# A change to a kernel

A Trainium2 kernel in raw Bass. Each change is traced through the code before it is run; then its result is given, and at the end why.

## The inputs

From the reference program:

~~~python
D_MODEL = 1024
BATCH = 1
SEQ = 256
DEPTH = 2
CHUNK = 64
N_PREV_CHUNKS = 8
BAND = CHUNK * (N_PREV_CHUNKS + 1)
MAX_REL = 128
HEAD_DIM = 64
MIX_WIDTH = D_MODEL
D_SB = MIX_WIDTH // 2
D_CA = MIX_WIDTH - D_SB
H_SB = D_SB // HEAD_DIM
H_CA = D_CA // HEAD_DIM
SB_QBLOCK = 128
D_FF = int(round(8 * D_MODEL / 3 / 256)) * 256
FFN_RESIDUAL = 0.5
ALPHA = (2 * DEPTH) ** 0.25
BETA_INIT = (8 * DEPTH) ** -0.25
LN_EPS = 1e-5
RMS_EPS = 1e-6
kernel_name = "hybrid_stickbreak_chunkattn_macaron_deepnorm"
_drawn_inputs = setup_inputs
def setup_inputs(seed: int = 0) -> dict:
    key = jax.random.key(seed)
    ks = jax.random.split(key, 32)
    f32 = jnp.float32
    L, D, F = DEPTH, D_MODEL, D_FF
    std_d = D ** -0.5
    std_f = F ** -0.5
    def nrm(k, shape, std):
        return jax.random.normal(k, shape, f32) * std
    def gain(k, shape):
        return 1.0 + 0.02 * jax.random.normal(k, shape, f32)
    x = jax.random.normal(ks[0], (BATCH, SEQ, D), f32)
    w_in = jnp.concatenate([
        nrm(ks[1], (L, D, D_SB), std_d),
        nrm(ks[2], (L, D, D_SB), std_d),
        nrm(ks[3], (L, D, D_SB), std_d * BETA_INIT),
        nrm(ks[4], (L, D, D_CA), std_d),
        nrm(ks[5], (L, D, D_CA), std_d),
        nrm(ks[6], (L, D, D_CA), std_d * BETA_INIT),
    ], axis=-1)
    return {
        "x": x,
        "ffn1_w_gate": nrm(ks[7], (L, D, F), std_d),
        "ffn1_w_up": nrm(ks[8], (L, D, F), std_d),
        "ffn1_w_down": nrm(ks[9], (L, F, D), std_f * BETA_INIT),
        "ln1_g": gain(ks[10], (L, D)),
        "ln1_b": 0.02 * jax.random.normal(ks[11], (L, D), f32),
        "w_in": w_in,
        "rel_bias": 0.1 * jax.random.normal(ks[12], (L, H_CA, 2 * MAX_REL + 1), f32),
        "sb_out_g": gain(ks[13], (L, D_SB)),
        "ca_out_g": gain(ks[14], (L, D_CA)),
        "w_out": nrm(ks[15], (L, MIX_WIDTH, D), MIX_WIDTH ** -0.5 * BETA_INIT),
        "ln2_g": gain(ks[16], (L, D)),
        "ln2_b": 0.02 * jax.random.normal(ks[17], (L, D), f32),
        "ffn2_w_gate": nrm(ks[18], (L, D, F), std_d),
        "ffn2_w_up": nrm(ks[19], (L, D, F), std_d),
        "ffn2_w_down": nrm(ks[20], (L, F, D), std_f * BETA_INIT),
        "ln3_g": gain(ks[21], (L, D)),
        "ln3_b": 0.02 * jax.random.normal(ks[22], (L, D), f32),
    }
def setup_inputs(seed=0):
    import zlib
    import numpy as np
    out = dict(_drawn_inputs(seed))
    spreads = {}
    factors = {}
    for name, (base, spread) in spreads.items():
        noise = np.random.default_rng([zlib.crc32(name.encode()), seed]).standard_normal(out[name].shape)
        drawn = base * np.exp(spread * noise) if base else spread * noise
        out[name] = __import__('jax').numpy.asarray(drawn.astype(out[name].dtype))
    for name, factor in factors.items():
        out[name] = (out[name] * factor).astype(out[name].dtype)
    return out
~~~

## The kernel

This version passes the check below. Parts that the changes do not touch are left out, as marked.

~~~python
from contextlib import ExitStack
import numpy as np
import concourse.bass as bass
from concourse import mybir
ALU = mybir.AluOpType
ACT = mybir.ActivationFunctionType
F32 = mybir.dt.float32
F32R = mybir.dt.float32r
I32 = mybir.dt.int32
AX_X = mybir.AxisListType.X
P = 128
D = 1024
T = 256
DEPTH = 2
F = 2816
HD = 64
HEADS = 8
MAX_REL = 128
BAND = 2 * MAX_REL + P
KC = D // P
FP = F // (2 * P)
UW = 2048
LN_EPS = 1e-5
RMS_EPS = 1e-6
ALPHA = float((2 * DEPTH) ** 0.25)
QSCALE = 1.0 / 8.0
NEG = -3.0e38
RSQRT_SEED = float(0x5F3759DF)
FFN_UNITS = 3 * FP
WIN_UNITS = 12
WOUT_UNITS = 4
UNITS = 2 * FFN_UNITS + WIN_UNITS + WOUT_UNITS
ATT0 = FFN_UNITS
FFN_BASE = (0, FFN_UNITS + WIN_UNITS + WOUT_UNITS)
def unit_slots():
    order = [n % 3 for n in range(FFN_UNITS)]
    order += [a % 3 for a in range(WIN_UNITS)] + [1, 0, 2, 1]
    order += [n % 3 for n in range(FFN_UNITS)]
    seen, before = [0, 0, 0], []
    for s in order:
        before.append(seen[s])
        seen[s] += 1
    return order, before, seen
LN_VARIANCE, LN_STEPS = 5, 10
SLOT, FILLED, PER_LAYER = unit_slots()
W_IN = [(kind, part, half) for kind, part in (("q", 0), ("k", 0), ("q", 1), ("k", 1), ("v", 0), ("v", 1))
        for half in range(2)]
SB_BANKS = [(1, (0, 1, 2, 3)), (0, (0, 1)), (0, (2, 3)), (1, (4, 5, 6, 7)), (0, (4, 5)), (0, (6, 7))]
SB_LATER = {1: 0, 2: 0, 4: 3, 5: 3}
CA_BANKS = [(0, (0, 1, 2, 3)), (1, (0, 1)), (1, (2, 3)), (0, (4, 5, 6, 7)), (1, (4, 5)), (1, (6, 7))]
def sb_view(tile, b):
    kb, heads = SB_BANKS[b]
    return tile[:, heads[0]:heads[-1] + 1, T:T + P] if kb else tile[:, heads[0]:heads[-1] + 1, 0:T]
def ca_view(tile, b):
    qb, heads = CA_BANKS[b]
    return tile[:, heads[0]:heads[-1] + 1, P:P + T] if qb else tile[:, heads[0]:heads[-1] + 1, 0:P]
def trunk(nc, x_in, stream, ln_gb, mix_g, rel_band, out):
    ctx = ExitStack()
    with ctx:
        def sb(name, shape, dt=F32):
            return ctx.enter_context(nc.sbuf_tensor(name, shape, dt))
        def sem(name):
            return ctx.enter_context(nc.semaphore(name))
        raw = sb("raw", [P, 3, UW])
        w_hi = sb("w_hi", [P, 3, UW], F32R)
        w_lo = sb("w_lo", [P, 3, UW], F32R)
        xT_hi = sb("xT_hi", [P, KC, T], F32R)
        xT_lo = sb("xT_lo", [P, KC, T], F32R)
        xn = sb("xn", [P, 2, D])
# ... lines 70 to 79 left out
        qT = sb("qT", [P, 8, T])
# ... lines 81 to 93 left out
        se = sb("se", [P, 16])
        rinv = sb("rinv", [P, 16])
        bank = [ctx.enter_context(nc.psum_tensor(f"bank{i}", [P, 512], F32)) for i in range(8)]
        Y = [[bank[4], bank[5]], [bank[6], bank[7]]]
        Z = [bank[2], bank[3]]
        refine = [sg, hf]
        SS = [bank[2], bank[3]]
        O = [[bank[4], bank[5]], [bank[0], bank[1]]]
        raw_ready = [sem(f"raw_ready{s}") for s in range(3)]
        hi_ready = sem("hi_ready")
        lo_ready = sem("lo_ready")
        unit_used = sem("unit_used")
        x_loaded = sem("x_loaded")
        consts = sem("consts")
        kzero = sem("kzero")
        pool_steps = sem("pool_steps")
        dve_steps = sem("dve_steps")
        xn_done = sem("xn_done")
        xa_done = sem("xa_done")
        xt_done = sem("xt_done")
        xhi_done = sem("xhi_done")
        xlo_done = sem("xlo_done")
        y_done = sem("y_done")
# ... lines 117 to 158 left out
        stored = sem("stored")
        def used(l, rel):
            return l * UNITS + (rel + 4)
        def split(l, rel):
            return l * UNITS + (rel + 4)
        def flat(tile):
            return tile[:, :, :].rearrange("p a b -> p (a b)")
        def by_head(psum, heads):
            return psum[:, :].rearrange("p (h s) -> p h s", h=len(heads))
        def it(l, f, j):
            return l * (2 * FP) + (f * FP) + j
        def phase(l, p):
            return l * 3 + p
        block = ctx.enter_context(nc.Block())
        @block.sync
        def _(sp):
            def load(slot, n, back=3):
                sp.wait_ge(lo_ready, n + (4 - back))
                sp.dma_start(raw[:, slot, :], stream[n]).then_inc(raw_ready[slot], 16)
            sp.dma_start(xn[:, :, :], x_in.rearrange("(b p) d -> p b d", p=P)).then_inc(x_loaded, 16)
            sp.sem_inc(lo_ready, 3)
            with sp.Fori(0, DEPTH) as l:
                with sp.Fori(0, (FFN_UNITS + WIN_UNITS) // 3) as i:
                    for s in range(3):
                        load(s, l * UNITS + i * 3 + s)
                for a in range(WOUT_UNITS):
                    rel = ATT0 + WIN_UNITS + a
                    load(SLOT[rel], l * UNITS + rel, back=2 if a == 0 else 3)
                for s in range(3):
                    load(s, l * UNITS + FFN_BASE[1] + s, back=2 if s == 1 else 3)
                with sp.Fori(1, FFN_UNITS // 3) as i:
                    for s in range(3):
                        load(s, l * UNITS + FFN_BASE[1] + i * 3 + s)
            sp.wait_ge(lo_ready, DEPTH * UNITS + 1)
            sp.dma_start(raw[:, 0, :], stream[DEPTH * UNITS - 1]).then_inc(raw_ready[0], 16)
            for tb in range(2):
                sp.wait_ge(xn_done, 4 * 3 * DEPTH - 2 * (1 - tb))
                sp.dma_start(out[tb * P:(tb + 1) * P, :], xn[:, tb, :]).then_inc(stored, 16)
            sp.wait_ge(stored, 32)
        @block.gpsimd
        def _(pool):
            nc.gpsimd.memset(ident, 0.0).then_inc(consts, 1)
            nc.gpsimd.memset(neg_tri, -1.0).then_inc(consts, 1)
            nc.gpsimd.memset(neg_one, -1.0).then_inc(consts, 1)
# ... lines 203 to 205 left out
            nc.gpsimd.memset(head_mean, 0.0).then_inc(consts, 1)
            pool.wait_ge(consts, 7)
            nc.gpsimd.affine_select(out=ident, in_=ident, compare_op=ALU.not_equal, fill=1.0,
                                    base=0, pattern=[[-1, P]], channel_multiplier=1).then_inc(consts, 1)
            nc.gpsimd.affine_select(out=neg_tri, in_=neg_tri, compare_op=ALU.is_ge, fill=0.0,
                                    base=0, pattern=[[-1, P]], channel_multiplier=1).then_inc(consts, 1)
            nc.gpsimd.affine_select(out=flip, in_=flip, compare_op=ALU.not_equal, fill=1.0,
                                    base=1 - P, pattern=[[1, P]], channel_multiplier=1).then_inc(consts, 1)
            pool.wait_ge(consts, 10)
            nc.gpsimd.memset(head_mean[0:HD, 0:HD], 1.0 / HD).then_inc(consts, 1)
            pool.wait_ge(consts, 11)
            nc.gpsimd.memset(head_mean[HD:P, HD:P], 1.0 / HD).then_inc(consts, 1)
            pool.wait_ge(consts, 12)
            nc.gpsimd.memset(kpad[:, :, :], 0.0).then_inc(kzero, 1)
            def load_lnp(n):
                pool.dma_start(lnp[:, :, :], ln_gb[n].partition_broadcast(P)).then_inc(lnp_ready, 16)
            def wait_alone(semaphore, value):
                pool.wait_ge(semaphore, value)
                pool.sem_inc(pool_steps, 1)
            def scale_x(tb):
                nc.gpsimd.tensor_scalar(xa[:, tb, :], xn[:, tb, :], ALPHA, None, ALU.mult).then_inc(xa_done, 1)
            def after_ln(l, p):
                for tb in range(2):
                    wait_alone(xn_done, phase(l, p) * 4 + (2 * tb + 2))
                    scale_x(tb)
            def causal(tiles, b, done):
                view = sb_view(tiles, b)[:, :, 0:P]
                nc.gpsimd.affine_select(out=view, in_=view, compare_op=ALU.is_gt, fill=0.0, base=0,
                                        pattern=[[0, len(SB_BANKS[b][1])], [1, P]],
                                        channel_multiplier=-1).then_inc(done, 1)
            load_lnp(0)
            pool.wait_ge(x_loaded, 16)
            scale_x(0)
            scale_x(1)
            with pool.Fori(0, DEPTH) as l:
                pool.dma_start(mixg[:, :], mix_g[l]).then_inc(att_par, 16)
                src = bass.AP(rel_band.tensor, l * (HEADS * BAND), [[1, P], [BAND, HEADS], [1, T]])
                pool.dma_start(flat(sp_t)[:, 0:HEADS * T].rearrange("p (h s) -> p h s", h=HEADS), src).then_inc(att_par, 16)
                wait_alone(att_par, (l + 1) * 32)
                nc.gpsimd.tensor_scalar(mixg[:, :], mixg[:, :], -0.5, None, ALU.mult).then_inc(gain_ready, 1)
                wait_alone(band_turned, (l + 1) * 4)
                nc.gpsimd.memset(band[0:64, :, 192:256], NEG).then_inc(band_ready, 1)
# ... lines 248 to 253 left out
                    if b > 0:
                        wait_alone(w_done, l * 6 + b)
                        causal(pr_t, b - 1, wm_done)
                after_ln(l, 1)
                load_lnp(l * 3 + 2)
                after_ln(l, 2)
                load_lnp((l + 1) * 3)
        @block.scalar
        def _(act):
            act.sem_inc(unit_used, 3)
            def split_hi(l, rel, slot, filled):
                act.wait_ge(raw_ready[slot], l * (16 * PER_LAYER[slot]) + 16 * (filled + 1))
                act.wait_ge(unit_used, used(l, rel - 3))
                nc.scalar.activation(w_hi[:, slot, :], raw[:, slot, :], ACT.Copy).then_inc(hi_ready, 1)
            def split_hi_at(l, rel):
                if rel == ATT0 + WIN_UNITS:
                    act.wait_ge(unit_used, used(l, rel - 2))
                split_hi(l, rel, SLOT[rel], FILLED[rel])
            def x_hi(count, tbs=(0, 1)):
                for g in [2 * tb + half for tb in tbs for half in range(2)]:
                    tb, half = divmod(g, 2)
                    act.wait_ge(xt_done, count * 4 + (g + 1))
                    nc.scalar.activation(xT_hi[:, 4 * half:4 * half + 4, tb * P:(tb + 1) * P],
                                         bank[g][:, :].rearrange("p (c t) -> p c t", c=4),
                                         ACT.Copy).then_inc(xhi_done, 1)
            def rstd(l, p, tb):
                n = phase(l, p) * 2 + tb
                act.wait_ge(ln_step, n * LN_STEPS + LN_VARIANCE)
                nc.scalar.activation(lt[:, tb, 0:1], mv[:, tb, 1:2], ACT.Ln, bias=eps[:, 0:1]).then_inc(lnv_done, 1)
                act.wait_ge(lnv_done, n + 1)
                nc.scalar.activation(lt[:, tb, 1:2], lt[:, tb, 0:1], ACT.Exp, scale=-0.5).then_inc(rstd_done, 1)
            def after_ln(l, p):
                for tb in range(2):
                    rstd(l, p, tb)
                    x_hi(phase(l, p + 1), (tb,))
            def ffn(l, f):
                base = FFN_BASE[f]
                first = FILLED[base:base + 3]
                def silu(j, rel):
                    act.wait_ge(unit_used, used(l, base + rel))
                    nc.scalar.activation(sg[:, :], bank[0][:, :], ACT.Silu).then_inc(silu_done, 1)
                if f == 1:
                    act.wait_ge(unit_used, used(l, base - 1))
                split_hi(l, base + 1, 1, first[1])
                split_hi(l, base + 2, 2, first[2])
                silu(0, 0)
                split_hi(l, base + 3, 0, first[0] + 1)
                def h_high(j, hi):
                    act.wait_ge(hf_done, it(l, f, j) + 1)
                    nc.scalar.activation(hi[:, :, :], hf[:, :].rearrange("p (c t) -> p c t", c=2),
                                         ACT.Copy).then_inc(hhi_done, 1)
                def step(j):
                    act.wait_ge(unit_used, used(l, base + 3 * j + 1))
                    h_high(j, h_hi)
                    split_hi(l, base + 3 * j + 4, 1, first[1] + 1 + j)
                    split_hi(l, base + 3 * j + 5, 2, first[2] + 1 + j)
                    silu(j + 1, 3 * j + 2)
                with act.Fori(0, FP - 2) as j:
                    step(j)
                    split_hi(l, base + 3 * j + 6, 0, first[0] + 2 + j)
                step(FP - 2)
                h_high(FP - 1, hl_hi)
                split_hi(l, base + FFN_UNITS, 0, first[0] + FP)
                nc.scalar.preload_act_table_set("natural_log_exp_and_others")
            def band_out(l, i):
                act.wait_ge(band_mm, l * 4 + (i + 1))
                nc.scalar.activation(band[:, 2 * i:2 * i + 2, :],
                                     bank[2 + i % 2][:, :].rearrange("p (h s) -> p h s", h=2),
                                     ACT.Copy).then_inc(band_turned, 1)
            def evacuate(l, a):
                kind, part, half = W_IN[a]
                two = bank[a % 2][:, :].rearrange("p (c t) -> p c t", c=2)
                act.wait_ge(unit_used, used(l, ATT0 + a))
                if kind == "q":
                    nc.scalar.activation(qT[:, 4 * part + 2 * half:4 * part + 2 * half + 2, :], two,
                                         ACT.Copy, scale=QSCALE).then_inc(unit_evac, 1)
                elif kind == "k":
                    h0 = 8 * part + 4 * half
                    nc.scalar.activation(kpad[0:64, h0:h0 + 4:2, :], two[0:64], ACT.Copy)
                    nc.scalar.activation(kpad[64:128, h0 + 1:h0 + 4:2, :], two[64:128],
                                         ACT.Copy).then_inc(unit_evac, 1)
                else:
                    c0 = 512 * part + 256 * half
                    nc.scalar.activation(v[:, :, c0:c0 + 256], two, ACT.Copy).then_inc(unit_evac, 1)
            def log_keep(l, b):
                e = ez[:, b % 2, :]
                act.wait_ge(z_done, l * 6 + (b + 1))
                if b >= 2:
                    act.wait_ge(sp_done, l * 6 + (b - 1))
                nc.scalar.activation(e, Z[b % 2][:, :], ACT.Abs).then_inc(az_done, 1)
                act.wait_ge(az_done, l * 6 + (b + 1))
                nc.scalar.activation(e, e, ACT.Exp, scale=-1.0).then_inc(ez_done, 1)
                act.wait_ge(ez_done, l * 6 + (b + 1))
                nc.scalar.activation(e, e, ACT.Ln, bias=1.0).then_inc(lz_done, 1)
            def weights(l, b):
                act.wait_ge(c_done, l * 6 + (b + 1))
                nc.scalar.activation(sb_view(pr_t, b), by_head(Z[b % 2], SB_BANKS[b][1]), ACT.Exp).then_inc(w_done, 1)
            def softmax_exp(l, b):
                qb, heads = CA_BANKS[b]
                act.wait_ge(nm_done, l * 6 + (b + 1))
                for i, h in enumerate(heads):
                    c = 8 * qb + h
                    s = ca_view(sp_t, b)[:, i, :]
                    last = nc.scalar.activation(s, s,
                                                ACT.Exp, bias=nmx[:, c:c + 1], accum_out=se[:, c:c + 1])
                last.then_inc(p_done, 1)
            def square(l, part, i):
                g = l * 4 + (2 * part + i)
                act.wait_ge(o_done, g + 1)
                if part == 1:
                    act.wait_ge(mix_done, g - 1)
                nc.scalar.activation(ez[:, i, :], O[part][i][:, :], ACT.Square).then_inc(sq_done, 1)
            def head_rstd(l, part, i):
                g = l * 4 + (2 * part + i)
                act.wait_ge(ss_done, g + 1)
                nc.scalar.activation(ez[:, i, :], SS[i][:, :], ACT.Ln, bias=eps[:, 1:2]).then_inc(lnr_done, 1)
                act.wait_ge(lnr_done, g + 1)
                nc.scalar.activation(ez[:, i, :], ez[:, i, :], ACT.Exp, scale=-0.5).then_inc(rr_done, 1)
                act.wait_ge(rr_done, g + 1)
                nc.scalar.activation(refine[i][:, :], ez[:, i, :], ACT.Square).then_inc(rsq_done, 1)
            def mixed_hi(l, part):
                act.wait_ge(unit_used, used(l, ATT0 + WIN_UNITS - 1))
                for i in range(2):
                    act.wait_ge(mix_done, l * 4 + (2 * part + i + 1))
                    c = slice(4 * part + 2 * i, 4 * part + 2 * i + 2)
                    nc.scalar.activation(xT_hi[:, c, :], qT[:, c, :], ACT.Copy).then_inc(mhi_done, 1)
            def attention(l):
# ... lines 381 to 411 left out
                mixed_hi(l, 0)
                split_hi_at(l, ATT0 + 13)
                square(l, 1, 0)
                square(l, 1, 1)
                split_hi_at(l, ATT0 + 14)
                head_rstd(l, 1, 0)
                head_rstd(l, 1, 1)
                split_hi_at(l, ATT0 + 15)
                mixed_hi(l, 1)
                split_hi_at(l, ATT0 + 16)
            split_hi(0, 0, 0, 0)
            x_hi(0)
            act.wait_ge(consts, 12)
            with act.Fori(0, DEPTH) as l:
                ffn(l, 0)
                rstd(l, 0, 0)
                x_hi(phase(l, 1), (0,))
                band_out(l, 0)
                band_out(l, 1)
                rstd(l, 0, 1)
                band_out(l, 2)
# ... lines 433 to 435 left out
                after_ln(l, 1)
                ffn(l, 1)
                after_ln(l, 2)
        @block.vector
        def _(dve):
            def split_lo(l, rel, slot):
                dve.wait_ge(hi_ready, l * UNITS + (rel + 1))
                nc.vector.tensor_tensor(w_lo[:, slot, :], raw[:, slot, :], w_hi[:, slot, :].bitcast(F32),
                                        ALU.subtract).then_inc(lo_ready, 1)
            def x_lo(count):
                for g in range(4):
                    tb, half = divmod(g, 2)
                    dve.wait_ge(xhi_done, count * 4 + (g + 1))
                    part = slice(4 * half, 4 * half + 4), slice(tb * P, (tb + 1) * P)
                    nc.vector.tensor_tensor(xT_lo[:, part[0], part[1]],
                                            bank[g][:, :].rearrange("p (c t) -> p c t", c=4),
                                            xT_hi[:, part[0], part[1]].bitcast(F32),
                                            ALU.subtract).then_inc(xlo_done, 1)
            def layer_norm(l, p):
                scale = 1.0 if p == 1 else 0.5
                dve.wait_ge(lnp_ready, phase(l, p) * 16 + 16)
                for tb in range(2):
                    n = phase(l, p) * 2 + tb
                    k = [0]
                    def done(ins):
                        k[0] += 1
                        ins.then_inc(ln_step, 1)
                    def after(count):
                        dve.wait_ge(ln_step, n * LN_STEPS + count)
                    halves = [slice(512 * half, 512 * half + 512) for half in range(2)]
                    dve.wait_ge(xa_done, n + 1)
                    for half, cols in enumerate(halves):
                        dve.wait_ge(y_done, n * 2 + (half + 1))
                        done(nc.vector.scalar_tensor_tensor(out=xn[:, tb, cols], in0=Y[tb][half][:, :],
                                                            scalar=scale, in1=xa[:, tb, cols],
                                                            op0=ALU.mult, op1=ALU.add))
                        after(k[0])
                        done(nc.vector.bn_stats(stats[:, tb, half, :], xn[:, tb, cols]))
                    after(k[0])
                    dve.sem_inc(dve_steps, 1)
                    done(nc.vector.bn_aggr(mv[:, tb, :], stats[:, tb, :, :].rearrange("p a b -> p (a b)")))
                    assert k[0] == LN_VARIANCE
                    after(k[0])
                    for cols in halves:
                        done(nc.vector.scalar_tensor_tensor(out=xn[:, tb, cols], in0=xn[:, tb, cols],
                                                            scalar=mv[:, tb, 0:1], in1=lnp[:, 0, cols],
                                                            op0=ALU.subtract, op1=ALU.mult))
                    done(nc.vector.tensor_scalar(lt[:, tb, 2:3], mv[:, tb, 1:2], LN_EPS, -0.5, ALU.add,
                                                 ALU.mult))
                    after(k[0])
                    dve.wait_ge(rstd_done, n + 1)
                    y = lt[:, tb, 1:2]
                    done(nc.vector.tensor_scalar(lt[:, tb, 3:4], y, y, lt[:, tb, 2:3], ALU.mult, ALU.mult))
                    after(k[0])
                    done(nc.vector.tensor_scalar(lt[:, tb, 4:5], lt[:, tb, 3:4], 1.5, y, ALU.add, ALU.mult))
                    assert k[0] == LN_STEPS
                    after(k[0])
                    for cols in halves:
                        nc.vector.scalar_tensor_tensor(out=xn[:, tb, cols], in0=xn[:, tb, cols],
                                                       scalar=lt[:, tb, 4:5], in1=lnp[:, 1, cols],
                                                       op0=ALU.mult, op1=ALU.add).then_inc(xn_done, 1)
            def ffn(l, f):
                base = FFN_BASE[f]
                def gated(step, rel, first=False):
                    if not first:
                        dve.wait_ge(hlo_done, step)
                    dve.wait_ge(silu_done, step + 1)
                    dve.wait_ge(unit_used, used(l, base + rel))
                    nc.vector.tensor_tensor(hf[:, :], sg[:, :], bank[1][:, :], ALU.mult).then_inc(hf_done, 1)
                def h_low(step, hi, lo):
                    dve.wait_ge(hhi_done, step + 1)
                    nc.vector.tensor_tensor(lo[:, :, :], hf[:, :].rearrange("p (c t) -> p c t", c=2),
                                            hi[:, :, :].bitcast(F32), ALU.subtract).then_inc(hlo_done, 1)
                split_lo(l, base + 1, 1)
                split_lo(l, base + 2, 2)
                gated(it(l, f, 0), 1, first=True)
                split_lo(l, base + 3, 0)
                def step(j):
                    h_low(it(l, f, j), h_hi, h_lo)
                    split_lo(l, base + 3 * j + 4, 1)
                    split_lo(l, base + 3 * j + 5, 2)
                    gated(it(l, f, j) + 1, 3 * j + 3)
                with dve.Fori(0, FP - 2) as j:
                    step(j)
                    split_lo(l, base + 3 * j + 6, 0)
                step(FP - 2)
                h_low(it(l, f, FP - 1), hl_hi, hl_lo)
                split_lo(l, base + FFN_UNITS, 0)
            def split_lo_at(l, rel):
                split_lo(l, rel, SLOT[rel])
            def softplus(l, b):
                dve.wait_ge(lz_done, l * 6 + (b + 1))
                nc.vector.scalar_tensor_tensor(out=sb_view(sp_t, b), in0=by_head(Z[b % 2], SB_BANKS[b][1]),
                                               scalar=0.0, in1=by_head(ez[:, b % 2, :], SB_BANKS[b][1]),
                                               op0=ALU.max, op1=ALU.add).then_inc(sp_done, 1)
            def scores(l, b):
                qb, heads = CA_BANKS[b]
                n, m = len(heads), 512 // len(heads)
                s = ca_view(sp_t, b)
                c = slice(8 * qb + heads[0], 8 * qb + heads[0] + n)
                dve.wait_ge(t_done, l * 6 + (b + 1))
                nc.vector.tensor_tensor(s, by_head(bank[6], heads),
                                        band[:, heads[0]:heads[0] + n, T - m:T], ALU.add).then_inc(sa_done, 1)
                dve.wait_ge(sa_done, l * 6 + (b + 1))
                nc.vector.tensor_reduce(mx[:, c], s, AX_X, ALU.max).then_inc(mx_done, 1)
                dve.wait_ge(mx_done, l * 6 + (b + 1))
                nc.vector.tensor_scalar(nmx[:, c], mx[:, c], -1.0, None, ALU.mult).then_inc(nm_done, 1)
            def normalise(l, b):
                qb, heads = CA_BANKS[b]
                c = slice(8 * qb + heads[0], 8 * qb + heads[-1] + 1)
                s = ca_view(sp_t, b)
                dve.wait_ge(p_done, l * 6 + (b + 1))
                nc.vector.reciprocal(rinv[:, c], se[:, c]).then_inc(rinv_done, 1)
                dve.wait_ge(rinv_done, l * 6 + (b + 1))
                r = rinv[:, c].unsqueeze(2).to_broadcast([P, len(heads), 512 // len(heads)])
                nc.vector.tensor_tensor(s, s, r, ALU.mult).then_inc(pn_done, 1)
            def turned(l, b):
                dve.wait_ge(x_done, l * 6 + (b + 1))
                nc.vector.tensor_copy(ca_view(sp_t, b), by_head(bank[7], CA_BANKS[b][1])).then_inc(pt_done, 1)
            def mix(l, part, i):
                g = l * 4 + (2 * part + i)
                y2, y = refine[i][:, :], ez[:, i, :]
                if part == 0 and i == 0:
                    dve.wait_ge(gain_ready, l + 1)
                dve.wait_ge(rsq_done, g + 1)
                nc.vector.scalar_tensor_tensor(out=y2, in0=SS[i][:, :], scalar=RMS_EPS, in1=y2,
                                               op0=ALU.add, op1=ALU.mult).then_inc(newton, 1)
                dve.wait_ge(newton, 2 * g + 1)
                nc.vector.scalar_tensor_tensor(out=y, in0=y2, scalar=-3.0, in1=y,
                                               op0=ALU.add, op1=ALU.mult).then_inc(newton, 1)
                dve.wait_ge(newton, 2 * g + 2)
                for k in range(2):
                    c = 4 * part + 2 * i + k
                    last = nc.vector.scalar_tensor_tensor(
                        out=qT[:, c, :], in0=O[part][i][:, k * T:(k + 1) * T], scalar=mixg[:, c:c + 1],
                        in1=ez[:, i, k * T:(k + 1) * T], op0=ALU.mult, op1=ALU.mult)
                last.then_inc(mix_done, 1)
            def mixed_lo(l, part):
                for i in range(2):
                    dve.wait_ge(mhi_done, l * 4 + (2 * part + i + 1))
                    c = slice(4 * part + 2 * i, 4 * part + 2 * i + 2)
                    nc.vector.tensor_tensor(xT_lo[:, c, :], qT[:, c, :], xT_hi[:, c, :].bitcast(F32),
                                            ALU.subtract).then_inc(mlo_done, 1)
            def attention(l):
                for rel in range(1, 6):
                    split_lo_at(l, ATT0 + rel)
                softplus(l, 0)
                split_lo_at(l, ATT0 + 6)
                dve.wait_ge(band_ready, l + 1)
                for b in range(5):
                    if b == 4:
# ... lines 587 to 609 left out
                turned(l, 5)
                split_lo_at(l, ATT0 + 12)
                mixed_lo(l, 0)
                split_lo_at(l, ATT0 + 13)
                split_lo_at(l, ATT0 + 14)
                mix(l, 1, 0)
                mix(l, 1, 1)
                mixed_lo(l, 1)
                split_lo_at(l, ATT0 + 15)
                split_lo_at(l, ATT0 + 16)
            split_lo(0, 0, 0)
            x_lo(0)
            with dve.Fori(0, DEPTH) as l:
                ffn(l, 0)
                layer_norm(l, 0)
                x_lo(phase(l, 1))
                attention(l)
                layer_norm(l, 1)
                x_lo(phase(l, 2))
                ffn(l, 1)
                layer_norm(l, 2)
                x_lo(phase(l, 3))
        @block.tensor
        def _(pe):
            def three(o, w, x, start, stop):
                nc.tensor.matmul(o, w[0], x[0], start=start, stop=False)
                nc.tensor.matmul(o, w[0], x[1], start=False, stop=False)
                return nc.tensor.matmul(o, w[1], x[0], start=False, stop=stop)
            def columns(l, rel, slot, out_bank, halves=(0, 1)):
                pe.wait_ge(lo_ready, split(l, rel))
                for c in halves:
                    for kc in range(KC):
                        w = slice(kc * 256 + c * P, kc * 256 + (c + 1) * P)
                        last = three(out_bank[:, c * T:(c + 1) * T], (w_hi[:, slot, w], w_lo[:, slot, w]),
                                     (xT_hi[:, kc, :], xT_lo[:, kc, :]), kc == 0, kc == KC - 1)
                if halves[-1] == 1:
                    last.then_inc(unit_used, 1)
            def rows(l, rel, slot, out_bank, halves=(0, 1)):
                pe.wait_ge(lo_ready, split(l, rel))
                for tb in halves:
                    for kc in range(KC):
                        w = slice(kc * 256, (kc + 1) * 256)
                        t = slice(tb * P, (tb + 1) * P)
                        last = three(out_bank[:, tb * 256:(tb + 1) * 256], (xT_hi[:, kc, t], xT_lo[:, kc, t]),
                                     (w_hi[:, slot, w], w_lo[:, slot, w]), kc == 0, kc == KC - 1)
                if halves[-1] == 1:
                    last.then_inc(unit_used, 1)
            def down(slot, hi, lo, c0, tbs, start=False, stop=False, halves=(0, 1)):
                for tb in tbs:
                    for half in halves:
                        for c in range(2):
                            w = slice(c * D + half * 512, c * D + half * 512 + 512)
                            t = slice(tb * P, (tb + 1) * P)
                            last = three(Y[tb][half][:, :], (hi[:, c0 + c, t], lo[:, c0 + c, t]),
                                         (w_hi[:, slot, w], w_lo[:, slot, w]),
                                         start and c == 0, stop and c == 1)
                return last
            def turn_x(tb, count=None, band_turned_by=None):
                if band_turned_by is not None:
                    pe.wait_ge(band_turned, band_turned_by)
                for half in range(2):
                    if count is not None:
                        pe.wait_ge(xn_done, (count - 1) * 4 + (2 * tb + half + 1))
                    for q in range(4):
                        c = (4 * half + q) * P
                        last = nc.tensor.transpose(bank[2 * tb + half][:, q * P:(q + 1) * P],
                                                   xn[:, tb, c:c + P], ident)
                    last.then_inc(xt_done, 1)
            def turn_band(l):
                pe.wait_ge(att_par, (l + 1) * 32)
                for i in range(4):
                    if i >= 2:
                        pe.wait_ge(band_turned, l * 4 + (i - 1))
                    nc.tensor.matmul(bank[2 + i % 2][:, :], flip, flat(sp_t)[:, i * 512:(i + 1) * 512], start=True,
                                     stop=True).then_inc(band_mm, 1)
            def keep_warm(count):
                for i in range(count):
                    nc.tensor.matmul(bank[3][:, :], ident, flat(table)[:, 0:512],
                                     start=True, stop=True)
            def first_columns(l, rel, count):
                pe.wait_ge(lo_ready, split(l, rel))
                for kh in range(2):
                    pe.wait_ge(xlo_done, count * 4 + (3 + kh))
                    for c in range(2):
                        for kc in range(4 * kh, 4 * kh + 4):
                            w = slice(kc * 256 + c * P, kc * 256 + (c + 1) * P)
                            o = bank[0][:, c * T:(c + 1) * T]
                            plain(o, w_hi[:, 0, w], xT_hi[:, kc, :], start=kc == 0 and c == 0)
                            plain(o, w_hi[:, 0, w], xT_lo[:, kc, :])
                            last = plain(o, w_lo[:, 0, w], xT_hi[:, kc, :], stop=kc == KC - 1)
                last.then_inc(unit_used, 1)
            def plain(o, w, x, start=False, stop=False):
                return nc.tensor.matmul(o, w, x, start=start, stop=stop, skip_group_check=True)
            def last_used(n, units):
                pe.wait_ge(y_done, n * 4 + 4)
                pe.sem_inc(unit_used, units)
            def ffn(l, f, count):
                base = FFN_BASE[f]
                first_columns(l, base, count)
                columns(l, base + 1, 1, bank[1])
                def gate_up(j):
                    pe.wait_ge(silu_done, it(l, f, j) + 1)
                    columns(l, base + 3 * j + 2, 2, bank[0])
                    pe.wait_ge(hf_done, it(l, f, j) + 1)
                    columns(l, base + 3 * j + 3, 0, bank[1])
                def step(j, start):
                    gate_up(j)
                    pe.wait_ge(hlo_done, it(l, f, j) + 1)
                    pe.wait_ge(lo_ready, split(l, base + 3 * j + 4))
                    down(1, h_hi, h_lo, 0, (0, 1), start=start).then_inc(unit_used, 1)
                step(0, True)
                with pe.Fori(1, FP - 2) as j:
                    step(j, False)
                gate_up(FP - 2)
                pe.wait_ge(hlo_done, it(l, f, FP - 1))
                pe.wait_ge(lo_ready, split(l, base + FFN_UNITS - 2))
                for tb in range(2):
                    last = down(1, h_hi, h_lo, 0, (tb,))
                    if tb == 1:
                        last.then_inc(unit_used, 1)
                    if tb == 0:
                        pe.wait_ge(hlo_done, it(l, f, FP))
                        pe.wait_ge(lo_ready, split(l, base + FFN_UNITS - 1))
                    for half in range(2):
                        down(2, hl_hi, hl_lo, 0, (tb,), stop=True, halves=(half,)).then_inc(y_done, 1)
                last_used(phase(l, 2 * f), 1)
# ... lines 736 to 746 left out
            def sb_sums(l, b):
                kb, heads = SB_BANKS[b]
                z = Z[b % 2]
                pe.wait_ge(spm_done, l * 6 + (b + 1))
                last = plain(z[:, :], neg_tri, sb_view(sp_t, b), stop=kb == 1)
                if kb == 0:
                    last = plain(by_head(z, heads)[:, :, P:T], neg_one, sp_t[:, heads[0]:heads[-1] + 1, T:T + P],
                                 stop=True)
                last.then_inc(c_done, 1)
# ... lines 756 to 770 left out
            def head_means(l, part):
                for i in range(2):
                    pe.wait_ge(sq_done, l * 4 + (2 * part + i + 1))
                    plain(SS[i][:, :], head_mean, ez[:, i, :], start=True, stop=True).then_inc(ss_done, 1)
# ... lines 775 to 785 left out
            def ca_turn(l, b):
                pe.wait_ge(pn_done, l * 6 + (b + 1))
                if b > 0:
                    pe.wait_ge(pt_done, l * 6 + b)
                n = 512 // len(CA_BANKS[b][1]) // P
                for q in range(4):
                    c = (q % n) * P
                    last = nc.tensor.transpose(bank[7][:, q * P:(q + 1) * P],
                                               ca_view(sp_t, b)[:, q // n, c:c + P], ident)
                last.then_inc(x_done, 1)
            def w_in(l, a, halves=(0, 1)):
                if a >= 2 and halves[0] == 0:
                    pe.wait_ge(unit_evac, l * WIN_UNITS + (a - 1))
                f = rows if W_IN[a][0] == "v" else columns
                f(l, ATT0 + a, SLOT[ATT0 + a], bank[a % 2], halves)
            def attention(l):
# ... lines 802 to 841 left out
                for i in range(2):
                    pe.wait_ge(mlo_done, l * 4 + (i + 1))
                    pe.wait_ge(lo_ready, split(l, rels[i]))
                    for tb in range(2):
                        last = down(SLOT[rels[i]], xT_hi, xT_lo, 2 * i, (tb,), start=i == 0)
                        if tb == 1:
                            last.then_inc(unit_used, 1)
                        elif i == 0:
                            head_means(l, 1)
                for tb in range(2):
                    for i in (2, 3):
                        if tb == 0:
                            pe.wait_ge(mlo_done, l * 4 + (i + 1))
                            pe.wait_ge(lo_ready, split(l, rels[i]))
                        for half in range(2):
                            last = down(SLOT[rels[i]], xT_hi, xT_lo, 2 * i, (tb,), stop=i == 3, halves=(half,))
                            if i == 3:
                                last.then_inc(y_done, 1)
                last_used(phase(l, 1), 2)
            pe.wait_ge(consts, 12)
            pe.wait_ge(x_loaded, 16)
            turn_x(0)
            turn_x(1)
            with pe.Fori(0, DEPTH) as l:
                ffn(l, 0, phase(l, 0))
                turn_x(0, phase(l, 1))
                turn_band(l)
                turn_x(1, phase(l, 1), (l + 1) * 4)
                attention(l)
                turn_x(0, phase(l, 2))
                keep_warm(5)
                turn_x(1, phase(l, 2))
# ... lines 874 to 877 left out
_ARGS = ["x", "ffn1_w_gate", "ffn1_w_up", "ffn1_w_down", "ln1_g", "ln1_b", "w_in", "rel_bias", "sb_out_g",
         "ca_out_g", "w_out", "ln2_g", "ln2_b", "ffn2_w_gate", "ffn2_w_up", "ffn2_w_down", "ln3_g", "ln3_b"]
def column_units(w):
    k, n = w.shape
    return w.reshape(k // P, P, n // 256, 256).transpose(2, 1, 0, 3).reshape(n // 256, P, UW)
def row_units(w):
    return w.reshape(w.shape[0] // 256, 2, P, D).transpose(0, 2, 1, 3).reshape(-1, P, UW)
def weight_stream(ins):
    units = []
    for l in range(DEPTH):
        for f in ("ffn1", "ffn2"):
            g, u = (column_units(ins[f"{f}_w_{k}"][l]) for k in ("gate", "up"))
            d = row_units(ins[f"{f}_w_down"][l])
            units += [g[0], u[0]]
            for j in range(FP - 1):
                units += [g[j + 1], u[j + 1], d[j]]
            units.append(d[FP - 1])
            if f == "ffn1":
                w = column_units(ins["w_in"][l])
                units += [w[6 * part + 2 * "qkv".index(kind) + half] for kind, part, half in W_IN]
                units += list(row_units(ins["w_out"][l]))
    return np.stack(units)
def kernel(**inputs):
    import concourse.bacc as bacc
    from concourse.bass_utils import run_bass_kernel_spmd
    ins = {k: np.asarray(inputs[k]) for k in _ARGS}
    ln = np.stack([np.stack([ins[f"ln{i}_{k}"] for k in "gb"], 1) for i in (1, 2, 3)], 1)
    ln = ln.reshape(DEPTH * 3, 2, D)
    ln = np.concatenate([ln, ln[:1]])
    mix = np.concatenate([ins["sb_out_g"], ins["ca_out_g"]], 1).reshape(DEPTH, KC, P).transpose(0, 2, 1)
    flipped = ins["rel_bias"][:, :, ::-1]
    rel = np.concatenate([np.repeat(flipped[:, :, :1], P - 1, axis=2), flipped], 2)
    arrays = {
        "x": ins["x"].reshape(T, D),
        "stream": weight_stream(ins),
        "ln_gb": ln,
        "mix_g": mix,
        "rel_band": rel,
    }
    arrays = {k: np.ascontiguousarray(a) for k, a in arrays.items()}
    nc = bacc.Bacc("TRN2", target_bir_lowering=False, num_devices=1)
    args = [nc.dram_tensor(k, a.shape, F32, kind="ExternalInput").ap() for k, a in arrays.items()]
    out = nc.dram_tensor("out", (T, D), F32, kind="ExternalOutput").ap()
# ... lines 921 to 924 left out
~~~

## The check

Each version is built for the chip and then run in the instruction-level simulator with its race detector on. The run must end, and the outputs must be finite and agree with the reference within bounds. A version can fail by a data race, a semaphore race, a deadlock, NaN or inf, wrong values, a read of memory that it has not written, or a refusal by the build. The simulator fills memory that was never written with NaN and refuses most reads of bytes that still belong to an earlier tile.

## Change 1, to the kernel above

~~~diff
--- before.py
+++ after.py
@@ -54,7 +54,7 @@
 def ca_view(tile, b):
     qb, heads = CA_BANKS[b]
     return tile[:, heads[0]:heads[-1] + 1, P:P + T] if qb else tile[:, heads[0]:heads[-1] + 1, 0:P]
-def trunk(nc, x_in, stream, ln_gb, mix_g, rel_band, out):
+def trunk(nc, x_in, xT_in, stream, ln_gb, mix_g, rel_band, out):
     ctx = ExitStack()
     with ctx:
         def sb(name, shape, dt=F32):
@@ -104,6 +104,9 @@
         lo_ready = sem("lo_ready")
         unit_used = sem("unit_used")
         x_loaded = sem("x_loaded")
+        xT_loaded = [sem(f"xT_loaded{half}") for half in range(2)]
+        first_hi = sem("first_hi")
+        first_lo = sem("first_lo")
         consts = sem("consts")
         kzero = sem("kzero")
         pool_steps = sem("pool_steps")
@@ -169,13 +172,20 @@
             return l * (2 * FP) + (f * FP) + j
         def phase(l, p):
             return l * 3 + p
+        HALVES = [slice(0, UW // 2), slice(UW // 2, UW)]
+        def load_parts(slot):
+            return HALVES if slot == 0 else [slice(0, UW)]
+        def loaded(l, slot, filled):
+            per = 16 * len(load_parts(slot))
+            return l * (per * PER_LAYER[slot]) + per * filled
         block = ctx.enter_context(nc.Block())
         @block.sync
         def _(sp):
             def load(slot, n, back=3):
                 sp.wait_ge(lo_ready, n + (4 - back))
-                sp.dma_start(raw[:, slot, :], stream[n]).then_inc(raw_ready[slot], 16)
-            sp.dma_start(xn[:, :, :], x_in.rearrange("(b p) d -> p b d", p=P)).then_inc(x_loaded, 16)
+                for c in load_parts(slot):
+                    sp.dma_start(raw[:, slot, c], stream[n][:, c]).then_inc(raw_ready[slot], 16)
+            sp.dma_start(qT[:, 0:4, :], xT_in[:, 0:4, :]).then_inc(xT_loaded[0], 16)
             sp.sem_inc(lo_ready, 3)
             with sp.Fori(0, DEPTH) as l:
                 with sp.Fori(0, (FFN_UNITS + WIN_UNITS) // 3) as i:
@@ -190,7 +200,8 @@
                     for s in range(3):
                         load(s, l * UNITS + FFN_BASE[1] + i * 3 + s)
             sp.wait_ge(lo_ready, DEPTH * UNITS + 1)
-            sp.dma_start(raw[:, 0, :], stream[DEPTH * UNITS - 1]).then_inc(raw_ready[0], 16)
+            for c in load_parts(0):
+                sp.dma_start(raw[:, 0, c], stream[DEPTH * UNITS - 1][:, c]).then_inc(raw_ready[0], 16)
             for tb in range(2):
                 sp.wait_ge(xn_done, 4 * 3 * DEPTH - 2 * (1 - tb))
                 sp.dma_start(out[tb * P:(tb + 1) * P, :], xn[:, tb, :]).then_inc(stored, 16)
@@ -234,6 +245,8 @@
                                         pattern=[[0, len(SB_BANKS[b][1])], [1, P]],
                                         channel_multiplier=-1).then_inc(done, 1)
             load_lnp(0)
+            pool.wait_ge(raw_ready[2], 16)
+            pool.dma_start(xn[:, :, :], x_in.rearrange("(b p) d -> p b d", p=P)).then_inc(x_loaded, 16)
             pool.wait_ge(x_loaded, 16)
             scale_x(0)
             scale_x(1)
@@ -260,11 +273,17 @@
                 load_lnp((l + 1) * 3)
         @block.scalar
         def _(act):
+            act.dma_start(qT[:, 4:8, :], xT_in[:, 4:8, :]).then_inc(xT_loaded[1], 16)
             act.sem_inc(unit_used, 3)
             def split_hi(l, rel, slot, filled):
-                act.wait_ge(raw_ready[slot], l * (16 * PER_LAYER[slot]) + 16 * (filled + 1))
+                act.wait_ge(raw_ready[slot], loaded(l, slot, filled + 1))
                 act.wait_ge(unit_used, used(l, rel - 3))
                 nc.scalar.activation(w_hi[:, slot, :], raw[:, slot, :], ACT.Copy).then_inc(hi_ready, 1)
+            def split_first_hi(l, rel, filled):
+                act.wait_ge(unit_used, used(l, rel - 3))
+                for c, done in zip(HALVES, (first_hi, hi_ready)):
+                    act.wait_ge(raw_ready[0], loaded(l, 0, filled) + (32 if done is hi_ready else 16))
+                    nc.scalar.activation(w_hi[:, 0, c], raw[:, 0, c], ACT.Copy).then_inc(done, 1)
             def split_hi_at(l, rel):
                 if rel == ATT0 + WIN_UNITS:
                     act.wait_ge(unit_used, used(l, rel - 2))
@@ -272,7 +291,7 @@
             def x_hi(count, tbs=(0, 1)):
                 for g in [2 * tb + half for tb in tbs for half in range(2)]:
                     tb, half = divmod(g, 2)
-                    act.wait_ge(xt_done, count * 4 + (g + 1))
+                    act.wait_ge(xt_done, (count - 1) * 4 + (g + 1))
                     nc.scalar.activation(xT_hi[:, 4 * half:4 * half + 4, tb * P:(tb + 1) * P],
                                          bank[g][:, :].rearrange("p (c t) -> p c t", c=4),
                                          ACT.Copy).then_inc(xhi_done, 1)
@@ -313,7 +332,7 @@
                     split_hi(l, base + 3 * j + 6, 0, first[0] + 2 + j)
                 step(FP - 2)
                 h_high(FP - 1, hl_hi)
-                split_hi(l, base + FFN_UNITS, 0, first[0] + FP)
+                split_first_hi(l, base + FFN_UNITS, first[0] + FP)
                 nc.scalar.preload_act_table_set("natural_log_exp_and_others")
             def band_out(l, i):
                 act.wait_ge(band_mm, l * 4 + (i + 1))
@@ -418,9 +437,13 @@
                 head_rstd(l, 1, 1)
                 split_hi_at(l, ATT0 + 15)
                 mixed_hi(l, 1)
-                split_hi_at(l, ATT0 + 16)
-            split_hi(0, 0, 0, 0)
-            x_hi(0)
+                split_first_hi(l, FFN_BASE[1], FILLED[FFN_BASE[1]])
+            for half, c in enumerate(HALVES):
+                part = slice(4 * half, 4 * half + 4)
+                act.wait_ge(xT_loaded[half], 16)
+                nc.scalar.activation(xT_hi[:, part, :], qT[:, part, :], ACT.Copy).then_inc(xhi_done, (3, 1)[half])
+                act.wait_ge(raw_ready[0], 16 * (half + 1))
+                nc.scalar.activation(w_hi[:, 0, c], raw[:, 0, c], ACT.Copy).then_inc((first_hi, hi_ready)[half], 1)
             act.wait_ge(consts, 12)
             with act.Fori(0, DEPTH) as l:
                 ffn(l, 0)
@@ -442,6 +465,15 @@
                 dve.wait_ge(hi_ready, l * UNITS + (rel + 1))
                 nc.vector.tensor_tensor(w_lo[:, slot, :], raw[:, slot, :], w_hi[:, slot, :].bitcast(F32),
                                         ALU.subtract).then_inc(lo_ready, 1)
+            def split_half_lo(half):
+                c = HALVES[half]
+                nc.vector.tensor_tensor(w_lo[:, 0, c], raw[:, 0, c], w_hi[:, 0, c].bitcast(F32),
+                                        ALU.subtract).then_inc((first_lo, lo_ready)[half], 1)
+            def split_first_lo(l, p, rel):
+                dve.wait_ge(first_hi, phase(l, p) + 1)
+                split_half_lo(0)
+                dve.wait_ge(hi_ready, l * UNITS + (rel + 1))
+                split_half_lo(1)
             def x_lo(count):
                 for g in range(4):
                     tb, half = divmod(g, 2)
@@ -520,7 +552,7 @@
                     split_lo(l, base + 3 * j + 6, 0)
                 step(FP - 2)
                 h_low(it(l, f, FP - 1), hl_hi, hl_lo)
-                split_lo(l, base + FFN_UNITS, 0)
+                split_first_lo(l, 2 * f + 1, base + FFN_UNITS)
             def split_lo_at(l, rel):
                 split_lo(l, rel, SLOT[rel])
             def softplus(l, b):
@@ -616,9 +648,14 @@
                 mix(l, 1, 1)
                 mixed_lo(l, 1)
                 split_lo_at(l, ATT0 + 15)
-                split_lo_at(l, ATT0 + 16)
-            split_lo(0, 0, 0)
-            x_lo(0)
+                split_first_lo(l, 2, FFN_BASE[1])
+            for half in range(2):
+                part = slice(4 * half, 4 * half + 4)
+                dve.wait_ge(xhi_done, (3, 4)[half])
+                nc.vector.tensor_tensor(xT_lo[:, part, :], qT[:, part, :], xT_hi[:, part, :].bitcast(F32),
+                                        ALU.subtract).then_inc(xlo_done, (3, 1)[half])
+                dve.wait_ge((first_hi, hi_ready)[half], 1)
+                split_half_lo(half)
             with dve.Fori(0, DEPTH) as l:
                 ffn(l, 0)
                 layer_norm(l, 0)
@@ -664,12 +701,11 @@
                                          (w_hi[:, slot, w], w_lo[:, slot, w]),
                                          start and c == 0, stop and c == 1)
                 return last
-            def turn_x(tb, count=None, band_turned_by=None):
+            def turn_x(tb, count, band_turned_by=None):
                 if band_turned_by is not None:
                     pe.wait_ge(band_turned, band_turned_by)
                 for half in range(2):
-                    if count is not None:
-                        pe.wait_ge(xn_done, (count - 1) * 4 + (2 * tb + half + 1))
+                    pe.wait_ge(xn_done, (count - 1) * 4 + (2 * tb + half + 1))
                     for q in range(4):
                         c = (4 * half + q) * P
                         last = nc.tensor.transpose(bank[2 * tb + half][:, q * P:(q + 1) * P],
@@ -687,8 +723,11 @@
                     nc.tensor.matmul(bank[3][:, :], ident, flat(table)[:, 0:512],
                                      start=True, stop=True)
             def first_columns(l, rel, count):
-                pe.wait_ge(lo_ready, split(l, rel))
                 for kh in range(2):
+                    if kh == 0:
+                        pe.wait_ge(first_lo, count + 1)
+                    else:
+                        pe.wait_ge(lo_ready, split(l, rel))
                     pe.wait_ge(xlo_done, count * 4 + (3 + kh))
                     for c in range(2):
                         for kc in range(4 * kh, 4 * kh + 4):
@@ -859,9 +898,6 @@
                                 last.then_inc(y_done, 1)
                 last_used(phase(l, 1), 2)
             pe.wait_ge(consts, 12)
-            pe.wait_ge(x_loaded, 16)
-            turn_x(0)
-            turn_x(1)
             with pe.Fori(0, DEPTH) as l:
                 ffn(l, 0, phase(l, 0))
                 turn_x(0, phase(l, 1))
@@ -907,8 +943,10 @@
     mix = np.concatenate([ins["sb_out_g"], ins["ca_out_g"]], 1).reshape(DEPTH, KC, P).transpose(0, 2, 1)
     flipped = ins["rel_bias"][:, :, ::-1]
     rel = np.concatenate([np.repeat(flipped[:, :, :1], P - 1, axis=2), flipped], 2)
+    x = ins["x"].reshape(T, D)
     arrays = {
-        "x": ins["x"].reshape(T, D),
+        "x": x,
+        "xT": x.reshape(T, KC, P).transpose(2, 1, 0),
         "stream": weight_stream(ins),
         "ln_gb": ln,
         "mix_g": mix,
~~~

### Trace

1. Diff hunks in order.
- `trunk` gains `xT_in`.
- New semaphores `xT_loaded[2]`, `first_hi`, `first_lo`.
- `HALVES`, `load_parts`, `loaded`: a slot 0 fill becomes two DMAs of 1024 columns each, 32 counts in total.
- SP: `load` loops over the parts. `x_in` leaves SP, and `xT_in[:, 0:4]` goes into `qT`. The final dummy load is split too.
- Pool: after `raw_ready[2]` reaches 16, it loads `xn`.
- ACT: DMA of the other half of `qT`; `split_first_hi`; `x_hi` uses `count - 1`; a new prologue.
- DVE: `split_half_lo`, `split_first_lo`, a new prologue.
- PE: `turn_x` loses its optional count, `first_columns` waits per half, and the prologue transposes go.
- Host: array `xT`.

2. Shapes of the new input. `x.reshape(T, KC, P).transpose(2, 1, 0)` is [128, 8, 256], with element [p, c, t] = x[t, 128c + p]. `qT` is [P, 8, T] in F32. The old path put the transpose of `xn[:, tb, c*128:...]` into `xT_hi[:, c, tb*P:...]`, which is the same layout. The dictionary order x, xT, stream matches the signature. The call itself is in the left-out part of `kernel`.

3. Prologue counts. ACT raises `xhi_done` by 3 and then 1, and DVE waits for 3 and then 4. DVE raises `xlo_done` by 3 and 1, and `first_columns` with count 0 waits for 3 and 4. Later, `x_lo(1)` waits for 4 + g + 1, so the total of 4 per phase is kept. The Trainium skill speaks of compute semaphores going up by 1. Does `then_inc(xhi_done, 3)` on an activation get refused? No printed line shows a builder refusal, so this stays a small open risk.

4. `xt_done`. PE made four increments in the old prologue; they are gone. The first `turn_x` is for phase 1, and `x_hi(1, ...)` now waits for 0 + g + 1. The two shift together.

5. Removed waits. PE's `x_loaded` wait went with `turn_x(0)` and `turn_x(1)`. Later readers of `xn` wait on `xn_done`. DVE first writes `xn` in `layer_norm` after `xa_done`, which Pool raises after `x_loaded`. Hence the late `xn` load is ordered before its users.

Pool's wait on `raw_ready[2]` for 16: unit 2 is loaded once SP passes `lo_ready >= 3`, which `sp.sem_inc(lo_ready, 3)` meets. The next slot 2 DMA, n = 5, needs `lo_ready >= 6`, so unit 2 was split and its 16 had fully arrived. Only the first DMA can meet this wait, and no cycle arises.

6. `qT` as a staging buffer. `evacuate` writes it after `unit_used` for a w_in unit. Those units follow `first_columns`, which waited for `xlo_done` 4, so DVE's reads of `qT` are over. The two DMAs have separate semaphores, `xT_loaded[0]` and `[1]`, so each wait names one DMA.

7. `first_hi` and `first_lo` counts. Prologue: 1. End of ffn 0 at l = 0: `split_first_lo(0, 1, 33)` waits for 2. End of attention: phase 2, waits for 3. End of ffn 1: phase 3, waits for 4. PE's `first_columns` waits for count + 1: 1 for ffn 0, 3 for ffn 1, 4 for layer 1's ffn 0. All agree. Unit 33 (a w_in unit, slot 0) goes through `first_columns` too: its first half waits for `first_lo` at 2, and its second half for `lo_ready`, which only the second half of the split raises.

8. `loaded` arithmetic. FP = 11, FFN_UNITS = 33, UNITS = 82. Slot 0 fills: 11 + 4 + 1 + 11 = 27 per layer. `loaded(l, 0, f)` = 864l + 32f. For unit 33, FILLED is 11; the two waits are 352 + 16 and 352 + 32. For unit 49, FILLED is 16: 512 + 16 and 512 + 32. For rel 82, filled is 16 + 11 = 27, giving 864, the next layer's base. The dummy at the end also gets two DMAs. Whole-slot `split_hi` on slot 0 waits for `loaded(l, 0, filled + 1)`, both parts. The totals are right.

9. Reuse of `raw` slot 0. `load(0, 3)` needs `lo_ready >= 4`: initial 3 plus the second-half split of unit 0. So ACT and DVE are both done with unit 0 before its bytes are overwritten. Between fills the semaphore is quiescent.

10. Within one fill, though, two DMAs are in flight on one semaphore. SP runs

`for c in load_parts(slot): sp.dma_start(raw[:, slot, c], stream[n][:, c]).then_inc(raw_ready[slot], 16)`

with no wait between them. ACT's prologue waits

`act.wait_ge(raw_ready[0], 16 * (half + 1))`

and at half = 0 reads `raw[:, 0, 0:1024]` at value 16. Can 16 be reached without the first DMA being complete? Each transfer is a [128, 1024] tile, so k = 16 engines, each adding 1 when its own share lands. The Trainium skill's DMA page states that completion is not FIFO per issuing engine, and that with two DMAs in flight on one semaphore a wait for 16(k + 1) can pass before DMA k has landed, because the next one's early completions fill the count.

11. By numbers: first-half counts 10 of 16, second-half counts 6 of 16, sum 16. ACT starts with six engines' shares of the first half missing. Could some other wait cover it? Ahead of that activation stand only `xT_loaded[0]` and the activation on `qT`; neither concerns `raw`. The same engine's ring does not fix it across the 16 engines.

12. The same shape recurs in `split_first_hi`: `loaded(l, 0, filled) + 16` for the first half, with `act.wait_ge(unit_used, used(l, rel - 3))` saying nothing of the DMA. So units 33, 49 and 82 repeat it. In the kernel before the change, `raw_ready` is one semaphore per slot with a single DMA in flight on each. `att_par` and `stored` carry two DMAs but are waited on only for the full 32. A wait at a partial value with two DMAs outstanding is new.

13. Engine order of the split halves of `w_hi`: the unit's earlier matmul readers are covered by `used(l, rel - 3)` before the first half. In the prologue nothing has read `w_hi`. That closes it.

14. Ranking. Counts, layouts, `qT` staging and the late `xn` load hold. The one clear fault is the half-fill wait on `raw_ready[0]`, which increments of either DMA can meet; it appears at the very first unit. Seen as data, it is also an unordered read of `raw`, but the ambiguous wait is its cause and is what would be met first. A pass would need the simulator to count same-queue DMAs as completing in order. The forecast is a semaphore race.

Verdict before the run: it fails with a semaphore race (chance of passing: 21 in 100).

### Result

The version failed with a semaphore race.

~~~text
SemaphoreRace: Activation (I-395) waits for semaphore $100 raw_ready0 >= 16, which can be met by SP (I-77) (incremented it to 16) and also by SP (I-82) (incremented it to 32): on hardware the wait may pass after either.
~~~

## Trying a fix

Steps 10 to 12 found this: the SemaphoreRace on raw_ready0 is the ACT wait for 16, with SP's I-77 and I-82 as the two half loads. Each half needs its own semaphore, also in `split_first_hi`, and whole-slot waits need both.

~~~diff
--- before.py
+++ after.py
@@ -101,4 +101,5 @@
         O = [[bank[4], bank[5]], [bank[0], bank[1]]]
         raw_ready = [sem(f"raw_ready{s}") for s in range(3)]
+        raw_half = sem("raw_half")
         hi_ready = sem("hi_ready")
         lo_ready = sem("lo_ready")
@@ -175,8 +176,9 @@
         HALVES = [slice(0, UW // 2), slice(UW // 2, UW)]
         def load_parts(slot):
-            return HALVES if slot == 0 else [slice(0, UW)]
+            if slot == 0:
+                return list(zip(HALVES, (raw_half, raw_ready[0])))
+            return [(slice(0, UW), raw_ready[slot])]
         def loaded(l, slot, filled):
-            per = 16 * len(load_parts(slot))
-            return l * (per * PER_LAYER[slot]) + per * filled
+            return l * (16 * PER_LAYER[slot]) + 16 * filled
         block = ctx.enter_context(nc.Block())
         @block.sync
@@ -184,6 +186,6 @@
             def load(slot, n, back=3):
                 sp.wait_ge(lo_ready, n + (4 - back))
-                for c in load_parts(slot):
-                    sp.dma_start(raw[:, slot, c], stream[n][:, c]).then_inc(raw_ready[slot], 16)
+                for c, ready in load_parts(slot):
+                    sp.dma_start(raw[:, slot, c], stream[n][:, c]).then_inc(ready, 16)
             sp.dma_start(qT[:, 0:4, :], xT_in[:, 0:4, :]).then_inc(xT_loaded[0], 16)
             sp.sem_inc(lo_ready, 3)
@@ -201,6 +203,6 @@
                         load(s, l * UNITS + FFN_BASE[1] + i * 3 + s)
             sp.wait_ge(lo_ready, DEPTH * UNITS + 1)
-            for c in load_parts(0):
-                sp.dma_start(raw[:, 0, c], stream[DEPTH * UNITS - 1][:, c]).then_inc(raw_ready[0], 16)
+            for c, ready in load_parts(0):
+                sp.dma_start(raw[:, 0, c], stream[DEPTH * UNITS - 1][:, c]).then_inc(ready, 16)
             for tb in range(2):
                 sp.wait_ge(xn_done, 4 * 3 * DEPTH - 2 * (1 - tb))
@@ -277,11 +279,12 @@
             act.sem_inc(unit_used, 3)
             def split_hi(l, rel, slot, filled):
-                act.wait_ge(raw_ready[slot], loaded(l, slot, filled + 1))
+                for _, ready in load_parts(slot):
+                    act.wait_ge(ready, loaded(l, slot, filled + 1))
                 act.wait_ge(unit_used, used(l, rel - 3))
                 nc.scalar.activation(w_hi[:, slot, :], raw[:, slot, :], ACT.Copy).then_inc(hi_ready, 1)
             def split_first_hi(l, rel, filled):
                 act.wait_ge(unit_used, used(l, rel - 3))
-                for c, done in zip(HALVES, (first_hi, hi_ready)):
-                    act.wait_ge(raw_ready[0], loaded(l, 0, filled) + (32 if done is hi_ready else 16))
+                for (c, ready), done in zip(load_parts(0), (first_hi, hi_ready)):
+                    act.wait_ge(ready, loaded(l, 0, filled + 1))
                     nc.scalar.activation(w_hi[:, 0, c], raw[:, 0, c], ACT.Copy).then_inc(done, 1)
             def split_hi_at(l, rel):
@@ -439,9 +442,9 @@
                 mixed_hi(l, 1)
                 split_first_hi(l, FFN_BASE[1], FILLED[FFN_BASE[1]])
-            for half, c in enumerate(HALVES):
+            for half, (c, ready) in enumerate(load_parts(0)):
                 part = slice(4 * half, 4 * half + 4)
                 act.wait_ge(xT_loaded[half], 16)
                 nc.scalar.activation(xT_hi[:, part, :], qT[:, part, :], ACT.Copy).then_inc(xhi_done, (3, 1)[half])
-                act.wait_ge(raw_ready[0], 16 * (half + 1))
+                act.wait_ge(ready, 16)
                 nc.scalar.activation(w_hi[:, 0, c], raw[:, 0, c], ACT.Copy).then_inc((first_hi, hi_ready)[half], 1)
             act.wait_ge(consts, 12)
~~~

Each semaphore of slot 0 now has one DMA in flight: the next fill waits on `lo_ready`, which follows ACT's waits on both halves. Every fill adds 16 to each, so 27 fills per layer and the closing dummy load still match `loaded`. One semaphore is added. The remaining risk is a fault hidden until now, in the new `qT` staging, `first_lo` or the left-out lines; the printed counts for these agree, so a pass is likely. Chance of passing: 82 in 100.

The patched version passed the check.

The pass bears out that separate semaphores for the two halves end the race, and that the counts in `loaded` still fit. The patch cures the fault: each half keeps its own wait, so the first half can still be split while the second loads, and nothing of the change is given up. The edits to `split_first_hi` and to the closing dummy load were not tested alone, and the patched version was not run on a chip.

## Why change 1 failed

The deciding rule is on the Trainium skill's DMA page: a DMA's 16 counts come from engines that finish independently, so with two DMAs in flight on one semaphore, the second's early counts can fill up the first's 16. Before the change, each `raw_ready` had one DMA per fill, and `load` waited on `lo_ready` before the next.

A chip could be harmed too: the same page reports stale reads from this arrangement in one test program on trn2. This kernel on a chip: not run.

The trace in hindsight. The forecast was right. Step 10 decided it, by putting 16 at half 0 beside two unordered DMAs on `raw_ready[0]`; step 11's 10 + 6 = 16 makes it concrete. The recounted figures of the failing version hold: 27 slot 0 fills per layer, 864 counts, first-half waits of 368 and 528 for units 33 and 49.

Step 3's doubt about raising `xhi_done` by 3 is settled as far as the check goes: the patched version keeps that line and passes. It also keeps the late `xn` load, the `qT` staging and the `first_hi` counts, so steps 5 to 7 stand there. Step 2 left the call in `kernel` to unprinted lines, without resting the verdict on it.

To carry over. When one DMA is split into two on the same semaphore, look for any wait at the partial count: unless the first is waited for before the second is issued, give each its own semaphore or wait only for the total, as `att_par` and `stored` do.
